# A change to a kernel

A Trainium2 kernel in raw Bass. Each change is traced through the code before it is run; then its result is given, and at the end why.

## The inputs

From the reference program:

~~~python
D_MODEL = 1024
BATCH = 1
SEQ = 256
DEPTH = 2
DEC_BATCH = 8
DEC_SEQ = 8
PAST_LEN = 2048
PAGE_SIZE = 128
SSD_HEAD_DIM = 64
SSD_WIDTH = D_MODEL
SSD_HEADS = SSD_WIDTH // SSD_HEAD_DIM
SSD_GROUPS = 2
SSD_STATE = 128
CONV_WIDTH = 4
CONV_DIM = SSD_WIDTH + 2 * SSD_GROUPS * SSD_STATE
SSD_CHUNK = 128
RET_HEADS = 4
RET_WIDTH = D_MODEL
RET_V_DIM = RET_WIDTH // RET_HEADS
RET_QK_DIM = RET_V_DIM // 2
RET_CHUNK = 128
ROPE_BASE = 10000.0
MIX_WIDTH = SSD_WIDTH + RET_WIDTH
IN_SIZES = (SSD_WIDTH, CONV_DIM, SSD_HEADS, RET_HEADS * RET_QK_DIM, RET_HEADS * RET_QK_DIM, RET_WIDTH, RET_WIDTH)
IN_DIM = SSD_WIDTH + CONV_DIM + SSD_HEADS + 2 * RET_HEADS * RET_QK_DIM + 2 * RET_WIDTH
N_MEM = 256
XA_HEADS = 4
XA_HEAD_DIM = D_MODEL // XA_HEADS
N_EGROUPS = 4
EXPERTS_PER_GROUP = 4
N_EXPERTS = N_EGROUPS * EXPERTS_PER_GROUP
TOP_K = 2
EXPERT_FF = D_MODEL // 2
RMS_EPS = 1e-6
kernel_name = 'hymba_ssd_retention_hmoe_decode_step'
~~~

The reference program's inputs, by name, type and shape:

~~~text
x_prompt: float32 [1, 256, 1024]
x_sample: float32 [8, 8, 1024]
mem_prompt: float32 [1, 256, 1024]
state_ssm: float32 [2, 8, 16, 64, 128]
state_conv: float32 [2, 8, 3, 1536]
state_ret: float32 [2, 8, 4, 128, 256]
cache_mem_k: float32 [2, 8, 256, 4, 256]
cache_mem_v: float32 [2, 8, 256, 4, 256]
norm_mix: float32 [2, 1024]
w_in: float32 [2, 1024, 5648]
conv_w: float32 [2, 4, 1536]
conv_b: float32 [2, 1536]
dt_bias: float32 [2, 16]
a_log: float32 [2, 16]
d_skip: float32 [2, 16]
ssd_gain: float32 [2, 1024]
ret_gain: float32 [2, 1024]
w_out: float32 [2, 2048, 1024]
norm_mem: float32 [2, 1024]
w_mq: float32 [2, 1024, 1024]
w_mk: float32 [2, 1024, 1024]
w_mv: float32 [2, 1024, 1024]
w_mo: float32 [2, 1024, 1024]
norm_ffn: float32 [2, 1024]
w_rg: float32 [2, 1024, 4]
b_rg: float32 [2, 4]
w_re: float32 [2, 1024, 16]
b_re: float32 [2, 16]
w_gate: float32 [2, 16, 1024, 512]
w_up: float32 [2, 16, 1024, 512]
w_down: float32 [2, 16, 512, 1024]
norm_final: float32 [1024]
~~~

## The kernel

This version passes the check below. Parts that the changes do not touch are left out, as marked.

~~~python
from contextlib import ExitStack
import numpy as np
import concourse.bass as bass
from concourse import mybir
F32 = mybir.dt.float32
ACT = mybir.ActivationFunctionType
ALU = mybir.AluOpType
AX = mybir.AxisListType
P = 128
DEPTH = 2
D = 1024
KD = D // P
SEQ = 256
DB, DS = 8, 8
NS = DB * DS
T = SEQ + NS
PAST = 2048
H, HD, G, N = 16, 64, 2, 128
CW = 4
CC = 12
RH, DK, DV = 4, 128, 256
M = 256
XH = 4
EG, EPG = 4, 4
E = 16
FC = 4
EPS = 1e-6
ROPE_BASE = 10000.0
BANK = 512
TOK0 = [0, 128, 256]
TOKN = [128, 128, 64]
SLAB = KD * P
QUAD = 4 * SLAB
RING = 4
Q_V, Q_K, Q_Q, Q_XBC, Q_DT, Q_Z, Q_G = 0, 2, 3, 4, 7, 8, 10
Q_STATE = 12
Q_OUT = 16
Q_MK, Q_MV, Q_MQ = 20, 22, 24
Q_KC, Q_VC = 26, 30
Q_MO = 34
Q_MOE = 36
QUADS = Q_MOE + 3 * E
REVS = QUADS // RING
assert QUADS % RING == 0 and Q_MOE % RING == 0
XW = CW - 1 + SEQ + DB * (CW - 1 + DS)
XS0 = CW - 1 + SEQ
XOUT = XW - (CW - 1)
def layout_of(sizes):
    at, n = {}, 0
    for name, size in sizes:
        at[name] = n
        n += size
    return at, n
CONSTS = [("ident", P), ("ones", P), ("rot", P), ("cos", T), ("sin", T), ("causal", P), ("causal_s", NS),
          ("decay", RH * P), ("decay_s", RH * NS), ("qdecay", RH * P), ("qdecay_s", RH * NS),
          ("kend", RH), ("kend_s", RH), ("own", DB), ("restart", T), ("rank", EPG), ("eps", 1)]
CAT, CN = layout_of(CONSTS)
PARAMS = [("norm_mix", KD), ("norm_mem", KD), ("norm_ffn", KD), ("norm_final", KD), ("ssd_gain", KD),
          ("ret_gain", KD), ("d_skip", KD), ("conv_b", CC), ("conv_w", CC * CW), ("dt_bias", 1), ("a_log", 1),
          ("route_b", EG + E), ("route_w", KD * (EG + E))]
PAT, PN = layout_of(PARAMS)
def gammas():
    return 1.0 - 2.0 ** (-5.0 - np.arange(RH))
def constants():
    c = np.zeros((P, CN), np.float64)
    def put(name, a):
        c[:a.shape[0], CAT[name]:CAT[name] + a.shape[1]] = a
    put("ident", np.eye(P))
    put("ones", np.ones((P, P)))
    half = DK // 2
# ... lines 71 to 75 left out
    pos = np.concatenate([np.arange(SEQ), np.tile(PAST + np.arange(DS), DB)]).astype(np.float32)
    inv = (np.float32(ROPE_BASE) ** (-np.arange(half, dtype=np.float32) / np.float32(half))).astype(np.float32)
    ang = (pos[None, :] * inv[:, None]).astype(np.float32).astype(np.float64)
    put("cos", np.tile(np.cos(ang), (2, 1)))
    put("sin", np.tile(np.sin(ang), (2, 1)))
# ... lines 81 to 89 left out
    put("qdecay", np.tile(np.concatenate([np.exp((np.arange(P) + 1) * g) for g in lg])[None], (P, 1)))
    put("qdecay_s", np.tile(np.concatenate([np.exp((np.arange(NS) % DS + 1) * g) for g in lg])[None], (P, 1)))
# ... lines 92 to 96 left out
    put("restart", np.tile(start[None], (H, 1)))
    put("rank", np.tile(np.arange(EPG, 0, -1.0)[None], (P, 1)))
    put("eps", np.full((P, 1), EPS))
    return c.astype(np.float32)
def build(nc, stream, params, consts, x_in, mem_in, y_out, st_out, conv_out, mk_out, mv_out):
    with ExitStack() as ctx:
        def sb(name, *shape):
            return ctx.enter_context(nc.sbuf_tensor(name, [P, *shape], F32))
        def sem(name):
            return ctx.enter_context(nc.semaphore(name))
        ring = sb("ring", RING, QUAD)
# ... lines 108 to 112 left out
        work = sb("work", work_n)
# ... lines 114 to 126 left out
        psum = ctx.enter_context(nc.psum_tensor("psum", [P, 8, BANK], F32))
        def view(tensor, at, *shape):
            n = int(np.prod(shape))
            v = tensor[:, at:at + n]
            if len(shape) == 1:
                return v
            names = "abcd"[:len(shape)]
            return v.rearrange(f"p ({' '.join(names)}) -> p {' '.join(names)}",
                               **{k: s for k, s in zip(names, shape)})
# ... lines 136 to 165 left out
        gates_all = view(work, 0, E, T)
        silu_gate = view(work, 5120, 2, T)
        hidden = view(work, 5760, FC, T)
        gate_row = view(work, 7040, T)
        one_row = view(work, 7360, 2, T)
        logits = view(work, 8000, 3, EG + E)
        R0 = 8100
        gmax = view(work, R0, 3)
        gsel = view(work, R0 + 10, 3, EG)
# ... lines 175 to 178 left out
        e1 = view(work, R0 + 140, 3, EPG)
        e2 = view(work, R0 + 160, 3, EPG)
# ... lines 181 to 185 left out
        gates_tok = view(work, R0 + 240, 3, EG, EPG)
        def k_(name, n, rows_=P, at=0):
            return cst[0:rows_, CAT[name] + at:CAT[name] + at + n]
        ident, ones = k_("ident", P), k_("ones", P)
        s_const = sem("s_const")
        loaded = [sem(f"s_loaded{s}") for s in range(RING)]
        freed = [sem(f"s_freed{s}") for s in range(RING)]
# ... lines 193 to 229 left out
        s_store = [sem(f"s_store{i}") for i in range(2)]
# ... lines 231 to 242 left out
        s_mkstore = sem("s_mkstore")
        s_mvstore = sem("s_mvstore")
# ... lines 245 to 256 left out
        s_rv = sem("s_rv")
        s_ra = sem("s_ra")
        s_gt = sem("s_gt")
        s_grow = sem("s_grow")
        s_orow = sem("s_orow")
        s_gb = sem("s_gb")
        s_gbout = sem("s_gbout")
        s_gate = sem("s_gate")
        s_up = sem("s_up")
        s_sg = sem("s_sg")
        s_hid = sem("s_hid")
        s_down = sem("s_down")
        s_added = sem("s_added")
        s_tstore = sem("s_tstore")
        s_ystore = sem("s_ystore")
        block = ctx.enter_context(nc.Block())
        NNORM = 3
        gam = gammas()
        def quad(eng, L, q):
            eng.wait_ge(loaded[q % RING], 16 * (L * REVS + q // RING + 1))
            return ring[:, q % RING, :]
        def tok(t):
            return slice(TOK0[t], TOK0[t] + TOKN[t])
        def heads_of(t):
            hb = BANK // TOKN[t]
            return hb, H // hb
        @block.sync
        def _(sp):
            sp.dma_start(x[:], x_in).then_inc(s_const, 16)
            sp.dma_start(cst[:], consts).then_inc(s_const, 16)
            sp.dma_start(par[:], params.rearrange("l p n -> p l n")).then_inc(s_const, 16)
            for n in range(DEPTH * REVS):
                for s in range(RING):
                    if n >= 1:
                        sp.wait_ge(freed[s], n)
                    sp.dma_start(ring[:, s, :], stream[n * RING + s]).then_inc(loaded[s], 16)
        @block.tensor
        def _(pe):
            def sums(L, k):
                pe.wait_ge(s_sq, L * NNORM + k + 1)
                for j in range(KD):
                    mm = pe.matmul(psum[:, 7, 0:T], ones, h[:, j, :], start=(j == 0), stop=(j == KD - 1))
                mm.then_inc(s_sum, 1)
            def transposes(outs_ins):
                for o, i in outs_ins:
                    mm = pe.transpose(o, i, ident[0:i.shape[0], 0:i.shape[0]])
                return mm
# ... lines 304 to 339 left out
                def turn(group, n):
                    nonlocal nt
                    if nt >= 2:
                        pe.wait_ge(s_tout, L * 19 + nt - 1)
                    b = 6 + nt % 2
                    transposes([(psum[0:n, b, i * P:(i + 1) * P], src) for i, src in enumerate(group)])\
                        .then_inc(s_t, 1)
                    nt += 1
# ... lines 348 to 489 left out
            def attention(L):
# ... lines 491 to 576 left out
                for c in range(KD):
# ... lines 578 to 585 left out
                    if c % 4 == 3:
                        pe.drain().then_inc(freed[(Q_MO + c // 4) % RING], 1)
            def moe(L):
                sums(L, 2)
# ... lines 590 to 596 left out
                pe.wait_ge(s_rv, 2 * (L + 1))
                for t in range(3):
                    mm = pe.transpose(psum[0:E, 5, TOK0[t]:TOK0[t] + TOKN[t]],
                                      gates_tok[0:TOKN[t], t, :, :], ident[0:TOKN[t], 0:TOKN[t]])
                mm.then_inc(s_gt, 1)
                for e in range(E):
                    pe.wait_ge(s_orow, L * E + e + 1)
                    if e >= 2:
                        pe.wait_ge(s_gbout, L * E + e - 1)
                    pe.matmul(psum[:, 6 + e % 2, 0:T], ones[0:E, :], one_row[0:E, e % 2, :],
                              start=True, stop=True).then_inc(s_gb, 1)
                pe.wait_ge(s_gbout, (L + 1) * E)
                with pe.Fori(0, E // 4) as i4:
                    for u in range(4):
                        seen = L * E * 4 + i4 * 16 + u * 4
                        rev = L * REVS + Q_MOE // RING + i4 * 3
                        for q in range(2):
                            s, dr = (3 * u + q) % RING, (3 * u + q) // RING
                            pe.wait_ge(loaded[s], 16 * (rev + dr + 1))
                            w = ring[:, s, :]
                            for f in range(2 * q, 2 * q + 2):
                                if f >= 2:
                                    pe.wait_ge(s_sg, seen + f - 1)
                                for j in range(KD):
                                    a = (2 * (f % 2)) * SLAB + j * P
                                    mm = pe.matmul(psum[:, f % 2, 0:T], w[:, a:a + P], h[:, j, :],
                                                   start=(j == 0), stop=(j == KD - 1))
                                mm.then_inc(s_gate, 1)
                                if f >= 2:
                                    pe.wait_ge(s_hid, seen + f - 1)
                                for j in range(KD):
                                    a = (2 * (f % 2) + 1) * SLAB + j * P
                                    mm = pe.matmul(psum[:, 2 + f % 2, 0:T], w[:, a:a + P], h[:, j, :],
                                                   start=(j == 0), stop=(j == KD - 1))
                                mm.then_inc(s_up, 1)
                            pe.drain().then_inc(freed[s], 1)
                        s, dr = (3 * u + 2) % RING, (3 * u + 2) // RING
                        pe.wait_ge(loaded[s], 16 * (rev + dr + 1))
                        w = ring[:, s, :]
                        for f in range(FC):
                            pe.wait_ge(s_hid, seen + f + 1)
                            for j in range(4):
                                a = (j * FC + f) * P
                                mm = pe.matmul(psum[:, 4 + j, 0:T], w[:, a:a + P], hidden[:, f, :],
                                               start=(f == 0), stop=(f == FC - 1), skip_group_check=True)
                                if f == FC - 1:
                                    mm.then_inc(s_down, 1)
                        for j in range(4, KD):
                            pe.wait_ge(s_added, (seen * 2) + j - 3)
                            for f in range(FC):
                                a = (j * FC + f) * P
                                mm = pe.matmul(psum[:, j, 0:T], w[:, a:a + P], hidden[:, f, :],
                                               start=(f == 0), stop=(f == FC - 1))
                            mm.then_inc(s_down, 1)
                        pe.drain().then_inc(freed[s], 1)
            pe.wait_ge(s_const, 48)
            for L in range(DEPTH):
# ... lines 654 to 658 left out
        def _(act):
            def square(L, k):
                if L or k:
                    if k == 0:
                        act.wait_ge(s_added, L * E * KD)
                    else:
                        act.wait_ge(s_xadd, L * 16 + 8 * k)
                act.activation(h[:], x[:], ACT.Square).then_inc(s_sq, 1)
                act.wait_ge(s_sum, L * NNORM + k + 1)
                act.activation(rstd[:], psum[:, 7, 0:T], ACT.Ln, scale=1.0 / D, bias=k_("eps", 1))
                act.drain()
                act.activation(rstd[:], rstd[:], ACT.Exp, scale=-0.5).then_inc(s_rstd, 1)
# ... lines 671 to 674 left out
                def evac(dst, func=ACT.Copy, rows_=P):
                    nonlocal n_evac
                    act.wait_ge(s_proj, L * 45 + n_evac + 1)
                    act.activation(dst, psum[0:rows_, n_evac % 4, 0:T], func).then_inc(s_evac, 1)
                    n_evac += 1
                def turned(dst, n, width):
                    nonlocal nt
                    act.wait_ge(s_t, L * 19 + nt + 1)
                    act.activation(dst, psum[0:n, 6 + nt % 2, 0:width], ACT.Copy).then_inc(s_tout, 1)
                    nt += 1
# ... lines 685 to 783 left out
            def attention(L):
# ... lines 785 to 820 left out
                for j in range(KD):
                    act.wait_ge(s_xo, L * 9 + j + 1)
                    act.activation(h[:, j, 0:SEQ], psum[:, j % 4, 0:SEQ], ACT.Copy).then_inc(s_xoout, 1)
                act.wait_ge(s_xo, (L + 1) * 9)
                act.activation(h[:, :, SEQ:T], psum[:, 4, :].rearrange("p (c t) -> p c t", c=KD), ACT.Copy)\
                    .then_inc(s_xoout, 1)
            def moe(L):
                square(L, 2)
                act.wait_ge(s_rv, 2 * L + 1)
                act.activation(gtmp, gtmp, ACT.Exp)
                act.activation(mt, mt, ACT.Exp)
                act.drain().then_inc(s_ra, 1)
                act.wait_ge(s_gt, L + 1)
                act.activation(gate_row[0:E, :], psum[0:E, 5, 0:T], ACT.Copy).then_inc(s_grow, 1)
                for e in range(E):
                    act.wait_ge(s_gb, L * E + e + 1)
                    act.activation(gates_all[:, e, :], psum[:, 6 + e % 2, 0:T], ACT.Copy).then_inc(s_gbout, 1)
                with act.Fori(0, E // 4) as i4:
                    for u in range(4):
                        seen = L * E * 4 + i4 * 16 + u * 4
                        for f in range(FC):
                            act.wait_ge(s_gate, seen + f + 1)
                            if f >= 2:
                                act.wait_ge(s_hid, seen + f - 1)
                            act.activation(silu_gate[:, f % 2, :], psum[:, f % 2, 0:T], ACT.Silu).then_inc(s_sg, 1)
# ... lines 846 to 852 left out
        def _(dve):
            def normed(L, k, gain, dst=h):
                dve.wait_ge(s_rstd, L * NNORM + k + 1)
                for j in range(KD):
                    a = PAT[gain] + j
                    ins = dve.scalar_tensor_tensor(out=dst[:, j, :], in0=x[:, j, :], scalar=par[:, min(L, 1), a:a + 1],
                                                   in1=rstd[:], op0=ALU.mult, op1=ALU.mult)
                ins.then_inc(s_h, 1)
# ... lines 861 to 902 left out
                dve.tensor_tensor_scan(acum_row[0:H, :], k_("restart", T, H), d[1], 0.0, ALU.mult, ALU.add)\
# ... lines 904 to 1012 left out
                    dve.tensor_tensor(kt, kt, k_("kend" + sfx, RH, n).unsqueeze(2).broadcast_to([n, RH, DK]), ALU.mult)
# ... lines 1014 to 1094 left out
            def first_of(mask, vals, top, tmp):
                dve.tensor_tensor(mask, vals, top.unsqueeze(2).broadcast_to([P, 3, EPG]), ALU.is_equal)
                dve.drain()
                dve.tensor_tensor(mask, mask, k_("rank", EPG).unsqueeze(1).broadcast_to([P, 3, EPG]), ALU.mult)
                dve.drain()
                dve.tensor_reduce(tmp, mask, AX.X, ALU.max)
                dve.drain()
                dve.tensor_tensor(mask, mask, tmp.unsqueeze(2).broadcast_to([P, 3, EPG]), ALU.is_equal)
                dve.drain()
            def moe(L):
                normed(L, 2, "norm_ffn")
# ... lines 1106 to 1118 left out
                dve.tensor_tensor(gtmp, gl, gmax.unsqueeze(2).broadcast_to([P, 3, EG]), ALU.subtract)
# ... lines 1120 to 1128 left out
                dve.drain()
                dve.tensor_reduce(m1, el, AX.X, ALU.max)
# ... lines 1131 to 1137 left out
                dve.tensor_tensor(mt, m2, m1, ALU.subtract)
                dve.drain().then_inc(s_rv, 1)
                dve.wait_ge(s_ra, L + 1)
                dve.tensor_reduce(gden, gtmp, AX.X, ALU.add)
# ... lines 1142 to 1154 left out
                for t in range(3):
                    dve.tensor_tensor(gates_tok[:, t], gsel[:, t, :].unsqueeze(2).broadcast_to([P, EG, EPG]),
                                      e1[:, t, :].unsqueeze(1).broadcast_to([P, EG, EPG]), ALU.mult)
                dve.drain().then_inc(s_rv, 1)
                for i in range(2):
                    dve.wait_ge(s_store[i], 16 * (5 - i) * (L + 1))
                dve.wait_ge(s_tstore, 16 * (L + 1))
                dve.wait_ge(s_mkstore, 16 * (L + 1))
                dve.wait_ge(s_mvstore, 16 * (L + 1))
                dve.wait_ge(s_grow, L + 1)
                for e in range(E):
                    if e >= 2:
                        dve.wait_ge(s_gb, L * E + e - 1)
                    dve.tensor_scalar(one_row[0:E, e % 2, :], gate_row[0:E, :], ident[0:E, e:e + 1], None, ALU.mult)\
                        .then_inc(s_orow, 1)
                with dve.Fori(0, E // 4) as i4:
                    for u in range(4):
                        seen = L * E * 4 + i4 * 16 + u * 4
                        for f in range(FC):
                            dve.wait_ge(s_up, seen + f + 1)
                            dve.wait_ge(s_sg, seen + f + 1)
                            sg = silu_gate[:, f % 2, :]
                            dve.tensor_tensor(sg, sg, psum[:, 2 + f % 2, 0:T], ALU.mult)
                            dve.drain()
                            dve.tensor_tensor(hidden[:, f, :], sg, gates_all[:, i4 * 4 + u, :], ALU.mult)\
                                .then_inc(s_hid, 1)
                        for j in range(KD):
                            dve.wait_ge(s_down, seen * 2 + j + 1)
                            dve.tensor_tensor(x[:, j, :], x[:, j, :], psum[:, 4 + j % 4, 0:T], ALU.add)\
                                .then_inc(s_added, 1)
# ... lines 1185 to 1191 left out
        def _(pool):
            for L in range(DEPTH):
                pool.wait_ge(s_raw_free, L + 1)
                pool.dma_start(conv_out[L], conv_tail[:]).then_inc(s_tstore, 16)
                pool.wait_ge(s_csout, L * 2 + 2)
                pool.wait_ge(s_kvout, L * 2 + 2)
                pool.dma_start(st_out[L, 0], states_out[:, 0, :]).then_inc(s_store[0], 16)
                for b in range(DB):
                    pool.wait_ge(s_newst, L * DB + b + 1)
                    pool.dma_start(st_out[L, 1 + b], states_out[:, (b + 1) % 2, :]).then_inc(s_store[(b + 1) % 2], 16)
                pool.wait_ge(s_mix, L + 1)
                pool.dma_start(mem[:], mem_in).then_inc(s_mem, 16)
                pool.wait_ge(s_mkvout, L * 16 + 8)
                pool.dma_start(mk_out[L], k_mem[:]).then_inc(s_mkstore, 16)
                pool.wait_ge(s_mkvout, L * 16 + 16)
                pool.dma_start(mv_out[L], vt_mem[:]).then_inc(s_mvstore, 16)
            pool.wait_ge(s_h, DEPTH * NNORM + 1)
            pool.dma_start(y_out, h[:]).then_inc(s_ystore, 16)
            pool.wait_ge(s_ystore, 16)
            for i in range(2):
                pool.wait_ge(s_store[i], 16 * (5 - i) * DEPTH)
            pool.wait_ge(s_mkstore, 16 * DEPTH)
            pool.wait_ge(s_mvstore, 16 * DEPTH)
            pool.wait_ge(s_tstore, 16 * DEPTH)
def kernel(x_prompt, x_sample, mem_prompt, state_ssm, state_conv, state_ret, cache_mem_k, cache_mem_v,
# ... lines 1217 to 1222 left out
    def features(a):
        a = f(a)
        return np.moveaxis(a.reshape(*a.shape[:-2], a.shape[-2] // P, P, a.shape[-1]), -3, -2)
    def slabs(w):
        k, c = w.shape
        return w.reshape(k // P, P, c // P, P).transpose(2, 1, 0, 3)
    def quads(w):
        w = w.reshape(w.shape[0], P, -1)
        per = QUAD // w.shape[2]
        return w.reshape(-1, per, P, w.shape[2]).transpose(0, 2, 1, 3).reshape(-1, P, QUAD)
    w_in, w_out = f(w_in), f(w_out)
    w_gate, w_up, w_down = f(w_gate), f(w_up), f(w_down)
# ... lines 1235 to 1237 left out
    stream = np.zeros((DEPTH, QUADS, P, QUAD), np.float32)
    for l in range(DEPTH):
        z, xbc, dt, q, k, v, g = [w_in[l][:, offs[i]:offs[i + 1]] for i in range(7)]
        st = stream[l]
# ... lines 1242 to 1255 left out
        for e in range(E):
# ... lines 1257 to 1259 left out
            st[Q_MOE + 3 * e + 2] = slabs(w_down[l, e]).transpose(1, 0, 2, 3).reshape(P, QUAD)
    params = np.zeros((DEPTH, P, PN), np.float32)
    def put(name, l, a):
        params[l, :a.shape[0], PAT[name]:PAT[name] + a.shape[1]] = a
    for l in range(DEPTH):
# ... lines 1265 to 1273 left out
        put("route_b", l, np.tile(np.concatenate([f(b_rg)[l], f(b_re)[l]])[None], (P, 1)))
# ... lines 1275 to 1287 left out
    aps = [nc.dram_tensor(n, a.shape, F32, kind="ExternalInput").ap() for n, a in ins.items()]
    aps += [nc.dram_tensor(n, s, F32, kind="ExternalOutput").ap() for n, s in outs.items()]
# ... lines 1290 to 1292 left out
    st = np.asarray(r["st_out"])
# ... lines 1294 to 1297 left out
    def memory(a):
        return np.asarray(a).transpose(0, 3, 2, 1).reshape(DEPTH, 1, M, XH, DV)
# ... lines 1300 to 1303 left out
~~~

## The check

Each version is built for the chip and then run in the instruction-level simulator with its race detector on. The run must end, and the outputs must be finite and agree with the reference within bounds. A version can fail by a data race, a semaphore race, a deadlock, NaN or inf, wrong values, a read of memory that it has not written, or a refusal by the build. The simulator fills memory that was never written with NaN and refuses most reads of bytes that still belong to an earlier tile. The race detector takes semaphore waits and drains, with what follows from them, as order. Queue order serves between TensorE's matmuls and transposes, except in the row-tile case below; on another engine it does not order a compute instruction's write after an earlier compute instruction's read, whatever the distance. It also counts as data races, when nothing orders them, two engines on one PSUM bank and 32-partition quadrant, reads included; two matmuls from different row tiles of one tiling mode into one bank and quadrant; and two Pool instructions in which different Q7 cores both read or both write the same 16 partitions, the cores being counted from each operand's start partition. A wait on an engine's compute instruction covers its earlier compute instructions. Most reads of SBUF or PSUM bytes last written under another tensor's name are refused, padding included.

## Change 1, to the kernel above

~~~diff
--- before.py
+++ after.py
@@ -25,6 +25,7 @@
 E = 16
 FC = 4
 EPS = 1e-6
+CAP = P
 ROPE_BASE = 10000.0
 BANK = 512
 TOK0 = [0, 128, 256]
@@ -53,7 +54,7 @@
     return at, n
 CONSTS = [("ident", P), ("ones", P), ("rot", P), ("cos", T), ("sin", T), ("causal", P), ("causal_s", NS),
           ("decay", RH * P), ("decay_s", RH * NS), ("qdecay", RH * P), ("qdecay_s", RH * NS),
-          ("kend", RH), ("kend_s", RH), ("own", DB), ("restart", T), ("rank", EPG), ("eps", 1)]
+          ("kend", RH), ("kend_s", RH), ("own", DB), ("restart", T), ("rank", EPG), ("eps", 1), ("slots", P)]
 CAT, CN = layout_of(CONSTS)
 PARAMS = [("norm_mix", KD), ("norm_mem", KD), ("norm_ffn", KD), ("norm_final", KD), ("ssd_gain", KD),
           ("ret_gain", KD), ("d_skip", KD), ("conv_b", CC), ("conv_w", CC * CW), ("dt_bias", 1), ("a_log", 1),
@@ -97,6 +98,7 @@
     put("restart", np.tile(start[None], (H, 1)))
     put("rank", np.tile(np.arange(EPG, 0, -1.0)[None], (P, 1)))
     put("eps", np.full((P, 1), EPS))
+    put("slots", np.tile(np.arange(1, CAP + 1.0)[None], (P, 1)))
     return c.astype(np.float32)
 def build(nc, stream, params, consts, x_in, mem_in, y_out, st_out, conv_out, mk_out, mv_out):
     with ExitStack() as ctx:
@@ -124,6 +126,7 @@
         decay_end = sb("decay_end", H)
         keep = sb("keep", H)
         conv_tail = sb("conv_tail", CC, (CW - 1) * (1 + DB))
+        spilt = ctx.enter_context(nc.sbuf_tensor("spilt", [P, DEPTH], mybir.dt.int32))
         psum = ctx.enter_context(nc.psum_tensor("psum", [P, 8, BANK], F32))
         def view(tensor, at, *shape):
             n = int(np.prod(shape))
@@ -163,13 +166,25 @@
         prob_t = view(work, 17408, XH, 2, T)
         xmax = view(work, 19968, 3, XH)
         xsum = view(work, 19980, 3, XH)
-        gates_all = view(work, 0, E, T)
-        silu_gate = view(work, 5120, 2, T)
-        hidden = view(work, 5760, FC, T)
+        chosen = view(work, 0, 3, EG, CAP)
+        chosen_t = view(work, 1536, EG, T)
+        h_tok = view(work, 2816, 3, D)
+        h_packed = view(work, 5888, KD, EG, CAP)
+        gates = view(work, 9984, EPG, EG, CAP)
+        h_group = view(work, 12032, KD, CAP)
+        y_group = view(work, 13056, D)
+        chosen_group = view(work, 14080, T)
+        silu_gate = view(work, 14400, 2, 2 * CAP)
+        hidden = view(work, 14912, FC, CAP)
+        gate_cols = view(work, 15424, 3, EPG, P)
+        all_gates = view(work, 0, E, T)
+        all_silu = view(work, 5120, 2, T)
+        all_hidden = view(work, 5760, FC, T)
         gate_row = view(work, 7040, T)
         one_row = view(work, 7360, 2, T)
-        logits = view(work, 8000, 3, EG + E)
-        R0 = 8100
+        all_w = view(work, 8192, 3, QUAD)
+        R0 = 20500
+        logits = view(work, R0 + 300, 3, EG + E)
         gmax = view(work, R0, 3)
         gsel = view(work, R0 + 10, 3, EG)
         gtmp = view(work, R0 + 30, 3, EG)
@@ -183,7 +198,11 @@
         mt = view(work, R0 + 200, 3)
         w1 = view(work, R0 + 210, 3)
         w2 = view(work, R0 + 220, 3)
-        gates_tok = view(work, R0 + 240, 3, EG, EPG)
+        slot = view(work, R0 + 230, 3)
+        over = view(work, R0 + 240, 3)
+        most = view(work, R0 + 250, 1)
+        ranked = view(work, R0 + 260, 3, EG)
+        spilt_gates = view(work, R0 + 400, 3, EG, EPG)
         def k_(name, n, rows_=P, at=0):
             return cst[0:rows_, CAT[name] + at:CAT[name] + at + n]
         ident, ones = k_("ident", P), k_("ones", P)
@@ -256,17 +275,40 @@
         s_route = sem("s_route")
         s_rv = sem("s_rv")
         s_ra = sem("s_ra")
-        s_gt = sem("s_gt")
-        s_grow = sem("s_grow")
-        s_orow = sem("s_orow")
-        s_gb = sem("s_gb")
-        s_gbout = sem("s_gbout")
+        s_ht = sem("s_ht")
+        s_htout = sem("s_htout")
+        s_cnt = sem("s_cnt")
+        s_chosen = sem("s_chosen")
+        s_pack = sem("s_pack")
+        s_packout = sem("s_packout")
+        s_gs = sem("s_gs")
+        s_gsout = sem("s_gsout")
+        s_ct = sem("s_ct")
+        s_ctout = sem("s_ctout")
+        s_group = sem("s_group")
         s_gate = sem("s_gate")
         s_up = sem("s_up")
         s_sg = sem("s_sg")
         s_hid = sem("s_hid")
         s_down = sem("s_down")
+        s_yg = sem("s_yg")
+        s_spread = sem("s_spread")
         s_added = sem("s_added")
+        s_spilt = sem("s_spilt")
+        d_start = sem("d_start")
+        d_loaded = sem("d_loaded")
+        d_gt = sem("d_gt")
+        d_grow = sem("d_grow")
+        d_orow = sem("d_orow")
+        d_gb = sem("d_gb")
+        d_gbout = sem("d_gbout")
+        d_gate = sem("d_gate")
+        d_up = sem("d_up")
+        d_sg = sem("d_sg")
+        d_hid = sem("d_hid")
+        d_down = sem("d_down")
+        d_added = sem("d_added")
+        d_end = sem("d_end")
         s_tstore = sem("s_tstore")
         s_ystore = sem("s_ystore")
         block = ctx.enter_context(nc.Block())
@@ -285,11 +327,21 @@
             sp.dma_start(x[:], x_in).then_inc(s_const, 16)
             sp.dma_start(cst[:], consts).then_inc(s_const, 16)
             sp.dma_start(par[:], params.rearrange("l p n -> p l n")).then_inc(s_const, 16)
-            for n in range(DEPTH * REVS):
-                for s in range(RING):
-                    if n >= 1:
-                        sp.wait_ge(freed[s], n)
-                    sp.dma_start(ring[:, s, :], stream[n * RING + s]).then_inc(loaded[s], 16)
+            for L in range(DEPTH):
+                for r in range(REVS):
+                    n = L * REVS + r
+                    for s in range(RING):
+                        if n >= 1:
+                            sp.wait_ge(freed[s], n)
+                        sp.dma_start(ring[:, s, :], stream[n * RING + s]).then_inc(loaded[s], 16)
+                sp.wait_ge(s_spilt, L + 1)
+                with sp.If(sp.value_load(spilt[0:1, L:L + 1], min_val=0, max_val=1) > 0):
+                    for e in range(E):
+                        sp.wait_ge(d_start, L * (E + 1) + e + 1)
+                        q = L * QUADS + Q_MOE + 3 * e
+                        sp.dma_start(all_w[:], stream[q:q + 3].rearrange("q p n -> p q n")).then_inc(d_loaded, 16)
+                with sp.Else():
+                    sp.sem_inc(d_loaded, 16 * E)
         @block.tensor
         def _(pe):
             def sums(L, k):
@@ -594,61 +646,134 @@
                         mm = pe.matmul(psum[0:TOKN[t], 6, t * 32:t * 32 + EG + E], h[:, j, tok(t)],
                                        par[:, L, a:a + EG + E], start=(j == 0), stop=(j == KD - 1))
                 mm.then_inc(s_route, 1)
-                pe.wait_ge(s_rv, 2 * (L + 1))
-                for t in range(3):
-                    mm = pe.transpose(psum[0:E, 5, TOK0[t]:TOK0[t] + TOKN[t]],
-                                      gates_tok[0:TOKN[t], t, :, :], ident[0:TOKN[t], 0:TOKN[t]])
-                mm.then_inc(s_gt, 1)
-                for e in range(E):
-                    pe.wait_ge(s_orow, L * E + e + 1)
+                for i in range(6):
+                    t, half = i // 2, i % 2
+                    if i >= 2:
+                        pe.wait_ge(s_htout, L * 6 + i - 1)
+                    transposes([(psum[0:TOKN[t], i % 2, c * P:(c + 1) * P], h[:, 4 * half + c, tok(t)])
+                                for c in range(4)]).then_inc(s_ht, 1)
+                pe.wait_ge(s_rv, 3 * L + 1)
+                for t in range(3):
+                    n = TOKN[t]
+                    o = psum[0:n, 5, t * 32:t * 32 + EG]
+                    for tt in range(t):
+                        pe.matmul(o, ones[:, 0:n], gsel[:, tt, :], start=(tt == 0), stop=False)
+                    pe.matmul(o, k_("causal", n, n), gsel[0:n, t, :], start=(t == 0), stop=True)
+                for t in range(3):
+                    n = TOKN[t]
+                    mm = pe.matmul(psum[:, 5, 96:96 + EG], ones[0:n, :], gsel[0:n, t, :], start=(t == 0), stop=(t == 2))
+                mm.then_inc(s_cnt, 1)
+                pe.wait_ge(s_htout, (L + 1) * 6)
+                pe.wait_ge(s_chosen, L * 2 + 1)
+                for j in range(KD):
+                    if j >= 4:
+                        pe.wait_ge(s_packout, L * KD + j - 3)
+                    for t in range(3):
+                        n = TOKN[t]
+                        mm = pe.matmul(psum[:, j % 4, :], h_tok[0:n, t, j * P:(j + 1) * P], chosen[0:n, t, :, :],
+                                       start=(t == 0), stop=(t == 2))
+                    mm.then_inc(s_pack, 1)
+                for g in range(EG):
+                    if g >= 2:
+                        pe.wait_ge(s_ctout, L * EG + g - 1)
+                    for t in range(3):
+                        n = TOKN[t]
+                        mm = pe.transpose(psum[:, 6 + g % 2, TOK0[t]:TOK0[t] + n], chosen[0:n, t, g, :],
+                                          ident[0:n, 0:n])
+                    mm.then_inc(s_ct, 1)
+                pe.wait_ge(s_chosen, L * 2 + 2)
+                for e in range(EPG):
                     if e >= 2:
-                        pe.wait_ge(s_gbout, L * E + e - 1)
-                    pe.matmul(psum[:, 6 + e % 2, 0:T], ones[0:E, :], one_row[0:E, e % 2, :],
-                              start=True, stop=True).then_inc(s_gb, 1)
-                pe.wait_ge(s_gbout, (L + 1) * E)
-                with pe.Fori(0, E // 4) as i4:
-                    for u in range(4):
-                        seen = L * E * 4 + i4 * 16 + u * 4
-                        rev = L * REVS + Q_MOE // RING + i4 * 3
+                        pe.wait_ge(s_gsout, L * EPG + e - 1)
+                    for t in range(3):
+                        n = TOKN[t]
+                        mm = pe.matmul(psum[:, 4 + e % 2, :], gate_cols[0:n, t, e, :], chosen[0:n, t, :, :],
+                                       start=(t == 0), stop=(t == 2))
+                    mm.then_inc(s_gs, 1)
+                pe.wait_ge(s_packout, (L + 1) * KD)
+                pe.wait_ge(s_gsout, (L + 1) * EPG)
+                pe.wait_ge(s_ctout, (L + 1) * EG)
+                with pe.Fori(0, EG) as g:
+                    pe.wait_ge(s_group, L * EG + g + 1)
+                    for u in range(EPG):
+                        seen = (L * E + g * EPG + u) * 2
+                        rev = L * REVS + Q_MOE // RING + g * 3
                         for q in range(2):
                             s, dr = (3 * u + q) % RING, (3 * u + q) // RING
                             pe.wait_ge(loaded[s], 16 * (rev + dr + 1))
                             w = ring[:, s, :]
-                            for f in range(2 * q, 2 * q + 2):
-                                if f >= 2:
-                                    pe.wait_ge(s_sg, seen + f - 1)
-                                for j in range(KD):
-                                    a = (2 * (f % 2)) * SLAB + j * P
-                                    mm = pe.matmul(psum[:, f % 2, 0:T], w[:, a:a + P], h[:, j, :],
-                                                   start=(j == 0), stop=(j == KD - 1))
-                                mm.then_inc(s_gate, 1)
-                                if f >= 2:
-                                    pe.wait_ge(s_hid, seen + f - 1)
-                                for j in range(KD):
-                                    a = (2 * (f % 2) + 1) * SLAB + j * P
-                                    mm = pe.matmul(psum[:, 2 + f % 2, 0:T], w[:, a:a + P], h[:, j, :],
-                                                   start=(j == 0), stop=(j == KD - 1))
-                                mm.then_inc(s_up, 1)
+                            for up in range(2):
+                                for i in range(2):
+                                    for j in range(KD):
+                                        a = (2 * i + up) * SLAB + j * P
+                                        mm = pe.matmul(psum[:, 2 * up + q, i * CAP:(i + 1) * CAP], w[:, a:a + P],
+                                                       h_group[:, j, :], start=(j == 0), stop=(j == KD - 1))
+                                mm.then_inc(s_up if up else s_gate, 1)
                             pe.drain().then_inc(freed[s], 1)
                         s, dr = (3 * u + 2) % RING, (3 * u + 2) // RING
                         pe.wait_ge(loaded[s], 16 * (rev + dr + 1))
                         w = ring[:, s, :]
                         for f in range(FC):
-                            pe.wait_ge(s_hid, seen + f + 1)
-                            for j in range(4):
-                                a = (j * FC + f) * P
-                                mm = pe.matmul(psum[:, 4 + j, 0:T], w[:, a:a + P], hidden[:, f, :],
-                                               start=(f == 0), stop=(f == FC - 1), skip_group_check=True)
-                                if f == FC - 1:
-                                    mm.then_inc(s_down, 1)
-                        for j in range(4, KD):
-                            pe.wait_ge(s_added, (seen * 2) + j - 3)
-                            for f in range(FC):
-                                a = (j * FC + f) * P
-                                mm = pe.matmul(psum[:, j, 0:T], w[:, a:a + P], hidden[:, f, :],
-                                               start=(f == 0), stop=(f == FC - 1))
+                            if f % 2 == 0:
+                                pe.wait_ge(s_hid, seen + f // 2 + 1)
+                            for half in range(2):
+                                a = f * D + half * BANK
+                                mm = pe.matmul(psum[:, 4 + half, :], hidden[:, f, :], w[:, a:a + BANK],
+                                               start=(u == 0 and f == 0), stop=(u == EPG - 1 and f == FC - 1))
+                        if u == EPG - 1:
                             mm.then_inc(s_down, 1)
                         pe.drain().then_inc(freed[s], 1)
+                    pe.wait_ge(s_yg, L * EG + g + 1)
+                    for j in range(KD):
+                        if j >= 2:
+                            pe.wait_ge(s_added, (L * EG + g) * KD + j - 1)
+                        pe.matmul(psum[:, 6 + j % 2, 0:T], y_group[:, j * P:(j + 1) * P], chosen_group,
+                                  start=True, stop=True).then_inc(s_spread, 1)
+                pe.wait_ge(s_spilt, L + 1)
+                with pe.If(pe.value_load(spilt[0:1, L:L + 1], min_val=0, max_val=1) > 0):
+                    dense(L)
+                with pe.Else():
+                    for sm, n in ((d_gt, 1), (d_gb, E), (d_gate, E * FC), (d_up, E * FC), (d_down, E * KD)):
+                        pe.sem_inc(sm, n)
+            def dense(L):
+                pe.wait_ge(d_start, L * (E + 1) + 1)
+                for t in range(3):
+                    mm = pe.transpose(psum[0:E, 5, TOK0[t]:TOK0[t] + TOKN[t]],
+                                      spilt_gates[0:TOKN[t], t, :, :], ident[0:TOKN[t], 0:TOKN[t]])
+                mm.then_inc(d_gt, 1)
+                for e in range(E):
+                    pe.wait_ge(d_orow, L * E + e + 1)
+                    if e >= 2:
+                        pe.wait_ge(d_gbout, L * E + e - 1)
+                    pe.matmul(psum[:, 6 + e % 2, 0:T], ones[0:E, :], one_row[0:E, e % 2, :],
+                              start=True, stop=True).then_inc(d_gb, 1)
+                pe.wait_ge(d_gbout, (L + 1) * E)
+                with pe.Fori(0, E) as e:
+                    seen = (L * E + e) * FC
+                    pe.wait_ge(d_loaded, (L * E + e + 1) * 16)
+                    for f in range(FC):
+                        if f >= 2:
+                            pe.wait_ge(d_sg, seen + f - 1)
+                        for j in range(KD):
+                            a = (2 * (f % 2)) * SLAB + j * P
+                            mm = pe.matmul(psum[:, f % 2, 0:T], all_w[:, f // 2, a:a + P], h[:, j, :],
+                                           start=(j == 0), stop=(j == KD - 1))
+                        mm.then_inc(d_gate, 1)
+                        if f >= 2:
+                            pe.wait_ge(d_hid, seen + f - 1)
+                        for j in range(KD):
+                            a = (2 * (f % 2) + 1) * SLAB + j * P
+                            mm = pe.matmul(psum[:, 2 + f % 2, 0:T], all_w[:, f // 2, a:a + P], h[:, j, :],
+                                           start=(j == 0), stop=(j == KD - 1))
+                        mm.then_inc(d_up, 1)
+                    pe.wait_ge(d_hid, seen + FC)
+                    for j in range(KD):
+                        if j >= 4:
+                            pe.wait_ge(d_added, seen * 2 + j - 3)
+                        for f in range(FC):
+                            mm = pe.matmul(psum[:, 4 + j % 4, 0:T], all_w[:, 2, f * D + j * P:f * D + (j + 1) * P],
+                                           all_hidden[:, f, :], start=(f == 0), stop=(f == FC - 1))
+                        mm.then_inc(d_down, 1)
             pe.wait_ge(s_const, 48)
             for L in range(DEPTH):
                 mixer(L)
@@ -660,7 +785,7 @@
             def square(L, k):
                 if L or k:
                     if k == 0:
-                        act.wait_ge(s_added, L * E * KD)
+                        act.wait_ge(d_end, L)
                     else:
                         act.wait_ge(s_xadd, L * 16 + 8 * k)
                 act.activation(h[:], x[:], ACT.Square).then_inc(s_sq, 1)
@@ -826,23 +951,48 @@
                     .then_inc(s_xoout, 1)
             def moe(L):
                 square(L, 2)
-                act.wait_ge(s_rv, 2 * L + 1)
+                for i in range(6):
+                    t, half = i // 2, i % 2
+                    act.wait_ge(s_ht, L * 6 + i + 1)
+                    act.activation(h_tok[0:TOKN[t], t, half * BANK:(half + 1) * BANK],
+                                   psum[0:TOKN[t], i % 2, :], ACT.Copy).then_inc(s_htout, 1)
+                act.wait_ge(s_rv, 3 * L + 2)
                 act.activation(gtmp, gtmp, ACT.Exp)
                 act.activation(mt, mt, ACT.Exp)
                 act.drain().then_inc(s_ra, 1)
-                act.wait_ge(s_gt, L + 1)
-                act.activation(gate_row[0:E, :], psum[0:E, 5, 0:T], ACT.Copy).then_inc(s_grow, 1)
-                for e in range(E):
-                    act.wait_ge(s_gb, L * E + e + 1)
-                    act.activation(gates_all[:, e, :], psum[:, 6 + e % 2, 0:T], ACT.Copy).then_inc(s_gbout, 1)
-                with act.Fori(0, E // 4) as i4:
-                    for u in range(4):
-                        seen = L * E * 4 + i4 * 16 + u * 4
+                for j in range(KD):
+                    act.wait_ge(s_pack, L * KD + j + 1)
+                    act.activation(h_packed[:, j, :, :], psum[:, j % 4, :].rearrange("p (g c) -> p g c", g=EG),
+                                   ACT.Copy).then_inc(s_packout, 1)
+                for e in range(EPG):
+                    act.wait_ge(s_gs, L * EPG + e + 1)
+                    act.activation(gates[:, e, :, :], psum[:, 4 + e % 2, :].rearrange("p (g c) -> p g c", g=EG),
+                                   ACT.Copy).then_inc(s_gsout, 1)
+                with act.Fori(0, EG) as g:
+                    for u in range(EPG):
+                        seen = (L * E + g * EPG + u) * 2
+                        for q in range(2):
+                            act.wait_ge(s_gate, seen + q + 1)
+                            act.activation(silu_gate[:, q, :], psum[:, q, 0:2 * CAP], ACT.Silu).then_inc(s_sg, 1)
+                    act.wait_ge(s_down, L * EG + g + 1)
+                    act.activation(y_group.rearrange("p (a b) -> p a b", a=2), psum[:, 4:6, :], ACT.Copy)\
+                        .then_inc(s_yg, 1)
+                act.wait_ge(s_spilt, L + 1)
+                with act.If(act.value_load(spilt[0:1, L:L + 1], min_val=0, max_val=1) > 0):
+                    act.wait_ge(d_gt, L + 1)
+                    act.activation(gate_row[0:E, :], psum[0:E, 5, 0:T], ACT.Copy).then_inc(d_grow, 1)
+                    for e in range(E):
+                        act.wait_ge(d_gb, L * E + e + 1)
+                        act.activation(all_gates[:, e, :], psum[:, 6 + e % 2, 0:T], ACT.Copy).then_inc(d_gbout, 1)
+                    with act.Fori(0, E) as e:
                         for f in range(FC):
-                            act.wait_ge(s_gate, seen + f + 1)
+                            act.wait_ge(d_gate, (L * E + e) * FC + f + 1)
                             if f >= 2:
-                                act.wait_ge(s_hid, seen + f - 1)
-                            act.activation(silu_gate[:, f % 2, :], psum[:, f % 2, 0:T], ACT.Silu).then_inc(s_sg, 1)
+                                act.wait_ge(d_hid, (L * E + e) * FC + f - 1)
+                            act.activation(all_silu[:, f % 2, :], psum[:, f % 2, 0:T], ACT.Silu).then_inc(d_sg, 1)
+                with act.Else():
+                    for sm, n in ((d_grow, 1), (d_gbout, E), (d_sg, E * FC)):
+                        act.sem_inc(sm, n)
             act.wait_ge(s_const, 48)
             for L in range(DEPTH):
                 mixer(L)
@@ -1102,6 +1252,11 @@
                 dve.tensor_tensor(mask, mask, tmp.unsqueeze(2).broadcast_to([P, 3, EPG]), ALU.is_equal)
                 dve.drain()
             def moe(L):
+                for i in range(2):
+                    dve.wait_ge(s_store[i], 16 * (5 - i) * (L + 1))
+                dve.wait_ge(s_tstore, 16 * (L + 1))
+                dve.wait_ge(s_mkstore, 16 * (L + 1))
+                dve.wait_ge(s_mvstore, 16 * (L + 1))
                 normed(L, 2, "norm_ffn")
                 dve.memset(logits[:], 0.0)
                 dve.drain()
@@ -1116,6 +1271,7 @@
                 dve.tensor_reduce(gmax, gl, AX.X, ALU.max)
                 dve.drain()
                 first_of(gsel, gl, gmax, mt)
+                dve.drain().then_inc(s_rv, 1)
                 dve.tensor_tensor(gtmp, gl, gmax.unsqueeze(2).broadcast_to([P, 3, EG]), ALU.subtract)
                 for t in range(3):
                     dve.tensor_tensor(epick[:, t], logits[:, t, EG:].rearrange("p (g e) -> p g e", g=EG),
@@ -1126,7 +1282,23 @@
                 dve.tensor_tensor(el, el, epick[:, :, 2, :], ALU.add)
                 dve.drain()
                 dve.tensor_tensor(el, el, epick[:, :, 3, :], ALU.add)
-                dve.drain()
+                dve.wait_ge(s_cnt, L + 1)
+                dve.memset(ranked, 0.0)
+                dve.drain()
+                for t in range(3):
+                    n = TOKN[t]
+                    dve.tensor_tensor(ranked[0:n, t, :], gsel[0:n, t, :], psum[0:n, 5, t * 32:t * 32 + EG], ALU.mult)
+                dve.tensor_reduce(most, psum[:, 5, 96:96 + EG], AX.X, ALU.max)
+                dve.drain()
+                dve.tensor_reduce(slot, ranked, AX.X, ALU.max)
+                dve.tensor_scalar(spilt[:, L:L + 1], most, float(CAP), None, ALU.is_gt)
+                dve.drain().then_inc(s_spilt, 1)
+                for t in range(3):
+                    n = TOKN[t]
+                    for g in range(EG):
+                        dve.tensor_scalar(chosen[0:n, t, g, :], k_("slots", CAP, n), slot[0:n, t:t + 1],
+                                          gsel[0:n, t, g:g + 1], ALU.is_equal, ALU.mult)
+                dve.drain().then_inc(s_chosen, 1)
                 dve.tensor_reduce(m1, el, AX.X, ALU.max)
                 dve.drain()
                 first_of(e1, el, m1, mt)
@@ -1153,35 +1325,68 @@
                 dve.tensor_tensor(e1, e1, e2, ALU.add)
                 dve.drain()
                 for t in range(3):
-                    dve.tensor_tensor(gates_tok[:, t], gsel[:, t, :].unsqueeze(2).broadcast_to([P, EG, EPG]),
-                                      e1[:, t, :].unsqueeze(1).broadcast_to([P, EG, EPG]), ALU.mult)
-                dve.drain().then_inc(s_rv, 1)
-                for i in range(2):
-                    dve.wait_ge(s_store[i], 16 * (5 - i) * (L + 1))
-                dve.wait_ge(s_tstore, 16 * (L + 1))
-                dve.wait_ge(s_mkstore, 16 * (L + 1))
-                dve.wait_ge(s_mvstore, 16 * (L + 1))
-                dve.wait_ge(s_grow, L + 1)
-                for e in range(E):
-                    if e >= 2:
-                        dve.wait_ge(s_gb, L * E + e - 1)
-                    dve.tensor_scalar(one_row[0:E, e % 2, :], gate_row[0:E, :], ident[0:E, e:e + 1], None, ALU.mult)\
-                        .then_inc(s_orow, 1)
-                with dve.Fori(0, E // 4) as i4:
-                    for u in range(4):
-                        seen = L * E * 4 + i4 * 16 + u * 4
+                    for e in range(EPG):
+                        dve.tensor_scalar(gate_cols[:, t, e, :], ones, e1[:, t, e:e + 1], None, ALU.mult)
+                dve.drain().then_inc(s_chosen, 1)
+                dve.tensor_scalar(over, slot, float(CAP), None, ALU.is_gt)
+                dve.drain()
+                dve.tensor_tensor(e2, e1, over.unsqueeze(2).broadcast_to([P, 3, EPG]), ALU.mult)
+                dve.drain()
+                for t in range(3):
+                    dve.tensor_tensor(spilt_gates[:, t], gsel[:, t, :].unsqueeze(2).broadcast_to([P, EG, EPG]),
+                                      e2[:, t, :].unsqueeze(1).broadcast_to([P, EG, EPG]), ALU.mult)
+                for g in range(EG):
+                    dve.wait_ge(s_ct, L * EG + g + 1)
+                    dve.tensor_copy(chosen_t[:, g, :], psum[:, 6 + g % 2, 0:T]).then_inc(s_ctout, 1)
+                dve.wait_ge(s_packout, (L + 1) * KD)
+                dve.wait_ge(s_gsout, (L + 1) * EPG)
+                dve.drain()
+                with dve.Fori(0, EG) as g:
+                    dve.tensor_copy(h_group, h_packed[:, :, g, :])
+                    dve.tensor_copy(chosen_group, chosen_t[:, g, :])
+                    dve.drain().then_inc(s_group, 1)
+                    for u in range(EPG):
+                        seen = (L * E + g * EPG + u) * 2
+                        for q in range(2):
+                            dve.wait_ge(s_up, seen + q + 1)
+                            dve.wait_ge(s_sg, seen + q + 1)
+                            sg = silu_gate[:, q, :]
+                            dve.tensor_tensor(sg, sg, psum[:, 2 + q, 0:2 * CAP], ALU.mult)
+                            dve.drain()
+                            dve.tensor_tensor(hidden[:, 2 * q:2 * q + 2, :], sg.rearrange("p (f c) -> p f c", f=2),
+                                              gates[:, u, g, :].unsqueeze(1).broadcast_to([P, 2, CAP]), ALU.mult)\
+                                .then_inc(s_hid, 1)
+                    for j in range(KD):
+                        dve.wait_ge(s_spread, (L * EG + g) * KD + j + 1)
+                        dve.tensor_tensor(x[:, j, :], x[:, j, :], psum[:, 6 + j % 2, 0:T], ALU.add)\
+                            .then_inc(s_added, 1)
+                with dve.If(dve.value_load(spilt[0:1, L:L + 1], min_val=0, max_val=1) > 0):
+                    dve.drain().then_inc(d_start, 1)
+                    dve.wait_ge(d_grow, L + 1)
+                    for e in range(E):
+                        if e >= 2:
+                            dve.wait_ge(d_gb, L * E + e - 1)
+                        dve.tensor_scalar(one_row[0:E, e % 2, :], gate_row[0:E, :], ident[0:E, e:e + 1], None,
+                                          ALU.mult).then_inc(d_orow, 1)
+                    with dve.Fori(0, E) as e:
+                        seen = (L * E + e) * FC
                         for f in range(FC):
-                            dve.wait_ge(s_up, seen + f + 1)
-                            dve.wait_ge(s_sg, seen + f + 1)
-                            sg = silu_gate[:, f % 2, :]
+                            dve.wait_ge(d_up, seen + f + 1)
+                            dve.wait_ge(d_sg, seen + f + 1)
+                            sg = all_silu[:, f % 2, :]
                             dve.tensor_tensor(sg, sg, psum[:, 2 + f % 2, 0:T], ALU.mult)
                             dve.drain()
-                            dve.tensor_tensor(hidden[:, f, :], sg, gates_all[:, i4 * 4 + u, :], ALU.mult)\
-                                .then_inc(s_hid, 1)
+                            dve.tensor_tensor(all_hidden[:, f, :], sg, all_gates[:, e, :], ALU.mult)\
+                                .then_inc(d_hid, 1)
                         for j in range(KD):
-                            dve.wait_ge(s_down, seen * 2 + j + 1)
+                            dve.wait_ge(d_down, seen * 2 + j + 1)
                             dve.tensor_tensor(x[:, j, :], x[:, j, :], psum[:, 4 + j % 4, 0:T], ALU.add)\
-                                .then_inc(s_added, 1)
+                                .then_inc(d_added, 1)
+                        dve.drain().then_inc(d_start, 1)
+                with dve.Else():
+                    for sm, n in ((d_start, E + 1), (d_orow, E), (d_hid, E * FC), (d_added, E * KD)):
+                        dve.sem_inc(sm, n)
+                dve.drain().then_inc(d_end, 1)
             dve.wait_ge(s_const, 48)
             for L in range(DEPTH):
                 mixer(L)
@@ -1257,7 +1462,7 @@
             gs, us = slabs(w_gate[l, e]), slabs(w_up[l, e])
             gu = np.stack([gs, us], 1).reshape(2 * FC, P, SLAB)
             st[Q_MOE + 3 * e:Q_MOE + 3 * e + 2] = quads(gu)
-            st[Q_MOE + 3 * e + 2] = slabs(w_down[l, e]).transpose(1, 0, 2, 3).reshape(P, QUAD)
+            st[Q_MOE + 3 * e + 2] = w_down[l, e].reshape(FC, P, D).transpose(1, 0, 2).reshape(P, QUAD)
     params = np.zeros((DEPTH, P, PN), np.float32)
     def put(name, l, a):
         params[l, :a.shape[0], PAT[name]:PAT[name] + a.shape[1]] = a
~~~

### Trace

1. Hunks in order.
   - Constants: `CAP = P`, and a `slots` table adding 128 columns to `cst`.
   - `spilt`: new int32 tensor `[P, 2]`.
   - Views of `work`: `chosen` through `gate_cols` at 0..16960, `all_*` for the dense path, `all_w` at 8192..20480, R0 moved to 20500, with `slot`, `over`, `most`, `ranked`, `logits`, `spilt_gates`.
   - Semaphores: five old ones (`s_gt` to `s_gbout`) go, the packing ones and the `d_*` set come.
   - SP: ring loop split per layer, then an If on `spilt` that loads `all_w`.
   - PE: six batches of four transposes into banks 0/1, counts in bank 5, packing in 0-3, chosen transposes in 6/7, gates in 4/5, a Fori over groups, spread in 6/7, then dense or sem_inc.
   - ACT: `h_tok`, `h_packed`, `gates`, `y_group` copies; `s_rv` wait changed; square waits `d_end`.
   - DVE: store waits moved first, `s_rv` increment added after `gsel`, the wait on `s_cnt`, `chosen`, `gate_cols`, group loop, dense branch; the old block with `gates_tok` and its increment removed.
   - Host: `w_down` order.

2. Views. `all_w` ends at 8192 + 12288 = 20480, below R0. `logits` is 20800..20860 and `spilt_gates` is 20900..20948. `gate_cols` is 15424 + 1536 = 16960. Packed views: `chosen` 0..1536, `chosen_t` 1536..2816, `h_tok` 2816..5888, `h_packed` 5888..9984, `gates` 9984..12032, `h_group` 12032..13056, `y_group` 13056..14080, `chosen_group` 14080..14400, `silu_gate` 14400..14912, `hidden` 14912..15424. None overlap. `work_n` is in a left-out line, so the bound at 20948 and the space total cannot be formed.

3. Can ACT write `h_tok` while a store DMA still reads `work`? DVE now waits `s_store`, `s_tstore`, `s_mkstore`, `s_mvstore` before `normed(L, 2, "norm_ffn")`, whose last instruction increments `s_h`. The PE's wait on `s_h` before routing is in left-out lines. The transposes that feed `s_ht` come after it, and ACT waits `s_ht` at `L * 6 + i + 1`. The DMAs' own triggers come from work finished before this, so the moved waits form no cycle.

4. Counting in bank 5, layer 0. For t=0 one matmul with start; t=1 has tt=0 with start, then causal; t=2 has tt=0, tt=1, then causal on 64 rows. The Trainium skill's PSUM page says a start clears bits over the bank's written quadrants, not data. Each group closes before the next opens, so finished sums at columns 0, 32 and 64 stay, and the group at 96 disturbs none of them. Whether `causal` holds 1 for s <= t is in a left-out line.

5. Who increments `s_rv`? Before the change two DVE lines did, per layer: the drain after `dve.tensor_tensor(mt, m2, m1, ALU.subtract)` and the drain after the `gates_tok` loop. The waits matched: ACT `2 * L + 1`, PE `2 * (L + 1)`. A hidden third increment would have let the PE read `gates_tok` too early in a version that passes, so the count was two.

   The change adds one, after `first_of(gsel, gl, gmax, mt)`. It also removes the one after `gates_tok`; the drain now after `gate_cols` increments `s_chosen`, and the `spilt_gates` loop increments nothing. The count is still two per layer: 1 and 2 in layer 0, 3 and 4 in layer 1.

6. The waits are now PE `pe.wait_ge(s_rv, 3 * L + 1)` and ACT `act.wait_ge(s_rv, 3 * L + 2)`. Layer 0: PE wants 1, met by the gsel drain; ACT wants 2, met by the `mt` drain. Layer 0 goes on.

   Layer 1: PE wants 4. After the gsel drain the value is 3. DVE then runs the `el` additions and reaches `dve.wait_ge(s_cnt, L + 1)`, which is 2. The second `s_cnt` increment sits on the last count matmul, behind the PE's wait for 4. The fourth `s_rv` increment sits after `mt`, which follows the DVE's `s_cnt` wait. So PE waits for DVE and DVE waits for PE. ACT would want 5, a value never reached either.

   Can another instruction lift `s_rv`? The printed changes add no other increment, and sem_inc in the Else branches lists only `d_*` semaphores. The cycle holds on every schedule.

7. Does anything stop layer 0 first? Banks during routing: ACT reads 0/1, DVE reads 6 for logits and later 5. The PE writes 6/7 and 4/5 only after `s_chosen` 1, whose drain follows the DVE reads of both banks. Packing in 0/1 waits for `s_htout` at 6.

8. Group loop, g=0, u=0. The PE increments `s_gate` to 1, `s_up` to 1, then 2 and 2. ACT writes `silu_gate[:, q]` after `s_gate`. DVE waits `s_up` and `s_sg`, multiplies, drains, and increments `s_hid`. For u=1 the PE's gate matmuls come after its waits for `s_hid` 2, so banks 0-3 and `silu_gate` are free. `s_down` rises once per group, and ACT waits `g + 1`. Last trip, g=3, u=3: seen = 30, and `s_hid` 31 and 32 exist.

9. Spread. j=2 of g=0 waits `s_added` 1, the add on bank 6. At g=1, j=0 relies on the DVE's `s_group` drain, which follows all eight adds of g=0. `y_group` is rewritten only after `s_down` of the next group, an increment behind the spread matmuls in PE completion order. `h_group` and `chosen_group` are rewritten after DVE has seen all eight `s_spread`.

10. Branches. `spilt` is written by `dve.tensor_scalar(spilt[:, L:L + 1], ...)` and drained into `s_spilt`; SP, PE and ACT wait for it, and DVE has drained. In layer 0 the Else totals match the dense totals: `d_start` 17, `d_orow` 16, `d_hid` 64, `d_added` 128, `d_loaded` 256. `d_end` 1 then admits layer 1's square. SP finishes layer 0's ring before the If, so no wait is stranded there.

11. Operands. `gate_cols` multiplies `ones` by a `[P, 1]` scalar of `e1`, all in SBUF. `ranked` is zeroed and drained before its partial writes, so rows 64..127 of t=2 are defined. `most` and the `ranked` products each take one PSUM input on DVE. The new `w_down` layout puts f at `f * D`, as the matmul slices it.

12. Weighing. The certain fault is the `s_rv` stride: waits step by three and increments by two, so layer 1's moe stops with PE waiting for 4 at value 3 and DVE waiting for `s_cnt` 2. Nothing printed fails earlier in layer 0; the remaining doubts are the left-out `work_n`, space and `causal`. The forecast is a deadlock in the second layer.

Verdict before the run: it deadlocks (chance of passing: 3 in 100).

### Result

The version deadlocked.

~~~text
DeadlockException: Deadlock detected!
simulate(): machine quiescent with 43 timeline(s) still parked — deadlock:
  core 0 I-347: parked on SemWait { wait: SyncWait { sync_type: semaphore, id: 105, ant_name: Some("s_freed0"), wait_mode: sem_ge_imm, wait_value: Some(31), wait_reg: None }, receive_overhead_ns: 0 }
  core 0 I-4929: parked on SemWait { wait: SyncWait { sync_type: semaphore, id: 174, ant_name: Some("s_rv"), wait_mode: sem_ge_imm, wait_value: Some(4), wait_reg: None }, receive_overhead_ns: 29 }
  core 0 I-6727: parked on SemWait { wait: SyncWait { sync_type: semaphore, id: 174, ant_name: Some("s_rv"), wait_mode: sem_ge_imm, wait_value: Some(5), wait_reg: None }, receive_overhead_ns: 8 }
[cut]
~~~

## Trying a fix

Step 6 found this, with step 5's count: with L = 1, the `s_rv` waits for 4 and 5 are the PE's `3 * L + 1` and ACT's `3 * L + 2`. Two increments a layer require stride 2. `s_freed0` at 31 is SP stalled behind the PE; the message is cut.

~~~diff
--- before.py
+++ after.py
@@ -653,5 +653,5 @@
                     transposes([(psum[0:TOKN[t], i % 2, c * P:(c + 1) * P], h[:, 4 * half + c, tok(t)])
                                 for c in range(4)]).then_inc(s_ht, 1)
-                pe.wait_ge(s_rv, 3 * L + 1)
+                pe.wait_ge(s_rv, 2 * L + 1)
                 for t in range(3):
                     n = TOKN[t]
@@ -957,5 +957,5 @@
                     act.activation(h_tok[0:TOKN[t], t, half * BANK:(half + 1) * BANK],
                                    psum[0:TOKN[t], i % 2, :], ACT.Copy).then_inc(s_htout, 1)
-                act.wait_ge(s_rv, 3 * L + 2)
+                act.wait_ge(s_rv, 2 * L + 2)
                 act.activation(gtmp, gtmp, ACT.Exp)
                 act.activation(mt, mt, ACT.Exp)
~~~

Layer 1's PE now waits for 3, which the `gsel` drain gives before the DVE waits for `s_cnt`; ACT waits for 4, given by the `mt` drain. Layer 0's counts stay 1 and 2, and no increment is added. The other new semaphores step by matching totals per layer. What remains is what the deadlock hid: the final values, which rest on the left-out `causal` table, and the reuse of `work` in layer 1's moe. A pass is likely. Chance of passing: 88 in 100.

The patched version passed the check.

The pass confirms the count of two `s_rv` increments per layer for both waits, and the values that the deadlock hid, on the branch that the check's inputs take; whether they take the `dense` branch is not printed. The patched version was not run on a chip. The patch cures the fault and gives up no overlap and no part of the change. The two lines were not tested apart. A third increment in DVE's `moe`, after `spilt_gates`, would fit the old waits, but nothing would wait for it.

## Why change 1 failed

The rule comes from the code: a cumulative wait must step per layer by the number of increments per layer. Before the change, two increments met strides of two, in `2 * L + 1` and `2 * (L + 1)`. Layer 0 cannot show a wrong stride, because `L` is 0 there. A chip would hang as well (not run): the Trainium skill's page on debugging hangs lists unsatisfiable semaphore waits as a cause.

The trace in hindsight. Step 6 decided it, on step 5's count of two increments per layer; both hold. Step 6 named both `s_rv` waits that the message shows, and the `s_cnt` cycle; the DVE's parked wait is not in the printed part of the message.

Step 5 ruled out a hidden third `s_rv` increment by inference, since parts of DVE's `moe` are left out; the parked waits and the pass agree with two. Step 3 rested on a left-out PE wait on `s_h`, step 2 left `work_n` and space open, and step 4 left `causal` open. The simulation having started settles that the build accepted the sizes. The patched version, which differs only in the two waits, settles the other two for the check. No run showed a second fault.

To carry over. When a change moves, adds or removes increments of a semaphore whose waits grow by a multiple of the layer index, recount the increments per layer and test the waits in the second layer, since layer 0 hides a wrong stride.
